# A change to a kernel

A Trainium2 kernel in raw Bass. Each change is traced through the code before it is run; then its result is given, and at the end why.

## The inputs

From the reference program:

~~~python
D_MODEL = 1024
BATCH = 1
SEQ = 128
DEPTH = 2
DEC_BATCH = 1
DEC_SEQ = 256
PAST_LEN = 128
GRID_W = 64
CHUNK = 128
EPS = 1e-6
A_GROUPS = 8
A_GROUP_DIM = 64
A_WIDTH = A_GROUPS * A_GROUP_DIM
B_HEADS = 8
B_QK_DIM = 64
B_V_DIM = 2 * B_QK_DIM
B_QK_WIDTH = B_HEADS * 2 * B_QK_DIM
B_WIDTH = B_HEADS * B_V_DIM
ROPE_THETA = 10000.0
ROPE_AXIS_DIM = B_QK_DIM // 2
ROPE_FREQS = ROPE_AXIS_DIM // 2
C_GROUPS = 4
C_GROUP_DIM = 128
C_WIDTH = C_GROUPS * C_GROUP_DIM
N_BRANCHES = 3
SPLIT_SIZES = (A_WIDTH, A_WIDTH, B_QK_WIDTH, B_QK_WIDTH, B_WIDTH, C_WIDTH, N_BRANCHES * D_MODEL)
IN_COLS = A_WIDTH * 2 + B_QK_WIDTH * 2 + B_WIDTH + C_WIDTH + N_BRANCHES * D_MODEL
N_EXPERTS = 16
N_EXPERT_GROUPS = 4
EXPERTS_PER_GROUP = N_EXPERTS // N_EXPERT_GROUPS
TOP_K = 2
D_EXPERT = 512
kernel_name = "hybrid_flow_prefix_diffattn_gmlp_fnet_moe"
_drawn_inputs = setup_inputs
def setup_inputs(seed: int = 0) -> dict:
    key = jax.random.key(seed)
    ks = iter(jax.random.split(key, 40))
    f32 = jnp.float32
    def nrm(shape, scale=1.0):
        return jax.random.normal(next(ks), shape, f32) * scale
    D = D_MODEL
    return {
        'x_prompt': nrm((BATCH, SEQ, D)),
        'x_sample': nrm((DEC_BATCH, DEC_SEQ, D)),
        'cache_k': nrm((DEC_BATCH, DEPTH, PAST_LEN, B_HEADS, 2 * B_QK_DIM)),
        'cache_v': nrm((DEC_BATCH, DEPTH, PAST_LEN, B_HEADS, B_V_DIM)),
        'c': nrm((DEC_BATCH, D)),
        'c_ctx': nrm((D,)),
        'w_mod': nrm((DEPTH, D, 6 * D), 0.1 * D ** -0.5),
        'b_mod': nrm((DEPTH, 6 * D), 0.02),
        'norm1_w': 1.0 + nrm((DEPTH, D), 0.02),
        'norm2_w': 1.0 + nrm((DEPTH, D), 0.02),
        'w_in': nrm((DEPTH, D, IN_COLS), D ** -0.5),
        'a_norm_w': 1.0 + nrm((DEPTH, A_WIDTH), 0.02),
        'a_w_s': nrm((DEPTH, A_GROUPS, CHUNK, CHUNK), CHUNK ** -0.5),
        'a_b_s': 1.0 + nrm((DEPTH, A_GROUPS, CHUNK), 0.1),
        'q_norm_w': 1.0 + nrm((DEPTH, B_QK_DIM), 0.02),
        'k_norm_w': 1.0 + nrm((DEPTH, B_QK_DIM), 0.02),
        'lambda_qk': nrm((DEPTH, 4, B_QK_DIM), 0.1),
        'subln_w': 1.0 + nrm((DEPTH, B_V_DIM), 0.02),
        'w_br_a': nrm((DEPTH, A_WIDTH, D), A_WIDTH ** -0.5),
        'w_br_b': nrm((DEPTH, B_WIDTH, D), B_WIDTH ** -0.5),
        'w_br_c': nrm((DEPTH, C_WIDTH, D), C_WIDTH ** -0.5),
        'w_out': nrm((DEPTH, D, D), D ** -0.5),
        'router_w': nrm((D, N_EXPERTS), D ** -0.5),
        'router_b': nrm((N_EXPERTS,), 0.01),
        'w_e_gate': nrm((DEPTH, N_EXPERTS, D, D_EXPERT), D ** -0.5),
        'w_e_up': nrm((DEPTH, N_EXPERTS, D, D_EXPERT), D ** -0.5),
        'w_e_down': nrm((DEPTH, N_EXPERTS, D_EXPERT, D), D_EXPERT ** -0.5),
    }
def setup_inputs(seed=0):
    import zlib
    import numpy as np
    out = dict(_drawn_inputs(seed))
    spreads = {}
    factors = {'cache_k': 3.346,
     'cache_v': 2.938,
     'norm1_w': 2.834,
     'norm2_w': 8.0,
     'a_norm_w': 8.0,
     'a_b_s': 8.0,
     'q_norm_w': 8.0,
     'k_norm_w': 2.8,
     'lambda_qk': 8.0,
     'subln_w': 8.0,
     'router_b': 6.254}
    for name, (base, spread) in spreads.items():
        noise = np.random.default_rng([zlib.crc32(name.encode()), seed]).standard_normal(out[name].shape)
        drawn = base * np.exp(spread * noise) if base else spread * noise
        out[name] = __import__('jax').numpy.asarray(drawn.astype(out[name].dtype))
    for name, factor in factors.items():
        out[name] = (out[name] * factor).astype(out[name].dtype)
    return out
~~~

## The kernel

This version passes the check below. Parts that the changes do not touch are left out, as marked.

~~~python
import math
import concourse.bass as bass
from concourse import mybir
F32 = mybir.dt.float32
F32R = mybir.dt.float32r
I32 = mybir.dt.int32
ACT = mybir.ActivationFunctionType
ALU = mybir.AluOpType
AX = mybir.AxisListType
P = 128
DEPTH = 2
D = 1024
NT = 3
T = NT * P
KD = D // P
W = 512
# ... lines 17 to 19 left out
DQ = 64
EPS = 1e-6
NE = 16
# ... lines 23 to 28 stand in the diff
W_IN_ORDER = [0, 1, 8, 2, 3, 4, 5, 6, 7]
BRANCHES = [("a", 0, 4), ("c", 2, 4), ("b", 1, 8)]
PAIRS_W_IN = 4 * len(W_IN_ORDER)
PAIRS_BR = sum(2 * (4 + s // 2) for _, _, s in BRANCHES)
PAIRS_OUT = 8
PAIRS_DENSE = PAIRS_W_IN + PAIRS_BR + PAIRS_OUT
# ... lines 35 to 43 stand in the diff
        USES.append(("gate", _g, _h, 4))
        USES.append(("br", _name, _h, _s // 2))
USES += [("out", 0, h, 4) for h in range(2)]
# ... lines 47 to 57 left out
R_NORM2 = R_MERGED + KD
R_BACK = R_NORM2 + KD
R_LOGITS = R_BACK + 4 * NT
# ... lines 61 to 67 stand in the diff
    acc_ready=len(USES), evac_act=N_IN + 6, evac_dve=8,
    v_sumsq=1, v_meansq=1, v_root=1, vn_done=1, ya_tok=1, ya_hi=4, ya_ready=4,
    yc_hi=4, yc_ready=4, dft_copied=4,
    qk_sumsq=6, qk_meansq=1, qk_root=1, qk_normed=1, rope_ready=1,
    lam_exp=1, lam_dot=1, lam_ready=1,
    qkT_acc=HEADS, qT_done=HEADS, kT_done=HEADS, score_acc=2 * HEADS, score_max=3 * HEADS,
    exp_done=3 * HEADS, diff_done=3 * HEADS, aT_acc=2 * HEADS, aT_copied=2 * HEADS,
# ... lines 75 to 86 stand in the diff
OVER_STEPS = dict(pe=14, act=10, dve=18, dma=16 * 6)
SLOT_BASE = 0
def build(nc, io):
    sems = {}
    def sem(name):
        if name not in sems:
            sems[name] = nc.alloc_semaphore(name)
        return sems[name]
    def at(name, l, k):
        return l * PER[name] + CREDIT.get(name, 0) + k
    top = [(nc.sbuf_base + 63) // 64 * 64]
    def place(name, shape, dt, offset=None):
        size = 4 * math.prod(shape[1:])
        if offset is None:
            offset = top[0]
            top[0] += (size + 31) // 32 * 32
        return nc.alloc_sbuf_tensor_at(name, shape, dt, offset=offset)
    def room(size):
        offset = top[0]
        top[0] += size
# ... lines 107 to 116 stand in the diff
    uv = place("uv", [P, NT, 2 * W], F32, r_uv)
    merged = place("merged", [P, NT, D], F32, r_uv)
    xn = place("xn", [P, NT, D], F32, r_uv)
    qk = place("qk", [P, HEADS, 2, NT, P], F32, r_qk)
    ybT = place("ybT", [P, HEADS, 2, T], F32R, r_qk)
# ... lines 122 to 147 left out
    eaT = place("eaT", [P, 2, 4, P], F32R, r_uv + 8192)
    h2 = place("h2", [P, 2, NT, D], F32R, r_qk)
    y = place("y", [P, NT, D], F32, r_vv)
    pick = place("pick", [P, NT, P], F32R, r_f)
    pickT = place("pickT", [P, 2, NT, P], F32R, r_f + 1536)
    oe = place("oe", [P, 2, D], F32R, r_ya)
    sg = place("sg", [P, W], F32, r_kc)
    ae = place("ae", [P, W], F32, r_kc + 2048)
# ... lines 156 to 158 left out
    iota = place("iota", [P, P], F32)
# ... lines 160 to 186 left out
    slot = place("slot", [P, NT, NE], F32)
    mask = place("mask", [P, NT, NE], F32)
    gate = place("gate", [P, NT, NE], F32)
# ... lines 190 to 192 left out
    ps = nc.alloc_psum_tensor("ps", [P, 8, W], F32)
# ... lines 194 to 197 left out
    w_eg = io["w_e_gate"].rearrange("l e k n -> (l e k) n")
    w_eu = io["w_e_up"].rearrange("l e k n -> (l e k) n")
    w_ed = io["w_e_down"].rearrange("l e k n -> (l e k) n")
    class Chain:
        def __init__(self, eng, name):
            self.eng, self.sem, self.n = eng, nc.alloc_semaphore(name), 0
        def link(self, ins):
            self.n += 1
            ins.then_inc(self.sem, 1)
            self.eng.wait_ge(self.sem, self.n)
    def over_at(eng, e, b, k):
        return e * (2 * OVER_STEPS[eng]) + ((b - 1) * OVER_STEPS[eng] + k)
    def second_pass(eng, l, turn):
        eng.wait_ge(sem("flag_ready"), at("flag_ready", l, 1))
        over = eng.value_load(flag[0:1, 0:1], min_val=0, max_val=1)
        with eng.If(over > 0):
            with eng.Fori(0, NE) as e:
                for b in (1, 2):
# ... lines 216 to 236 stand in the diff
        for t in range(NT):
            src = io["x_prompt"][0, :, :] if t == 0 else io["x_sample"][0, (t - 1) * P:t * P, :]
            sp.dma_start(x[:, t, :], src).then_inc(sem("x_in"), 16)
        for l in range(DEPTH):
# ... lines 241 to 245 left out
            for kind, which, half, pairs in USES:
                for k in range(pairs // 2):
                    if kind == "in":
                        load(l, c, w_in, l * D + k * W, which * W)
                    elif kind == "gate":
                        load(l, c, w_in, l * D + k * W, IN_COLS - 3 * D + which * D + half * W)
                    elif kind == "br":
                        load(l, c, w_br[which], l * pairs * 2 * P + k * W, half * W)
                    else:
# ... lines 255 to 267 stand in the diff
                    src = (w_eg, w_eg, w_eu, w_eu, w_ed, w_ed)[i]
                    row = (l * NE + e) * (D if i < 4 else W) + (i % 2 * W if i < 4 else 0)
                    col = 0 if i < 4 else (i % 2) * W
                    sp.dma_start(raw[:, 0, :, :], src[bass.ds(row, 4 * P), col:col + W].rearrange("(k p) n -> p k n", p=P)
                                 ).then_inc(sem(f"over_dma{l}"), 16)
            second_pass(sp, l, turn)
        sp.wait_ge(sem("x_ready"), at("x_ready", DEPTH - 1, 1))
        for t in range(NT):
            dst = io["y_prompt"][0, :, :] if t == 0 else io["y_sample"][0, (t - 1) * P:t * P, :]
            sp.dma_start(dst, x[:, t, :]).then_inc(sem("y_out"), 16)
        sp.wait_ge(sem("y_out"), 16 * NT)
    def tensor_program(pe):
        T3 = ((0, 0), (0, 1), (1, 0))
        def mm3(out, act_hl, w_hl, start, stop):
            for n, (i, j) in enumerate(T3):
                ins = pe.matmul(out, act_hl[i], w_hl[j], start=start and n == 0, stop=stop and n == 2)
            return ins
# ... lines 285 to 294 stand in the diff
        pe.wait_ge(sem("const_in"), 16 * N_CONST)
        transpose(ps[:, 0, 0:16], crow[:, :]).then_inc(sem("crow_acc"), 1)
        pe.sem_inc(sem("pair_used"), CREDIT["pair_used"])
        pe.wait_ge(sem("cs_ready"), 2)
        for l in range(DEPTH):
            for n in range(MOD_BLOCKS):
                if n >= 2:
                    pe.wait_ge(sem("modrow_done"), at("modrow_done", l, n - 1))
                elif l > 0:
                    pe.wait_ge(sem("comb_done"), at("comb_done", l - 1, 6 * NE))
                for q in range(4):
# ... lines 306 to 312 left out
                    last.then_inc(sem("pair_used"), 1)
# ... lines 314 to 359 left out
                            pe.wait_ge(sem("evac_dve"), at("evac_dve", l, prev + 1 - act_done(prev + 1)))
# ... lines 361 to 394 left out
                            pe.sem_inc(sem("pair_used"), 1)
                        else:
                            last.then_inc(sem("pair_used"), 1)
# ... lines 398 to 521 left out
            for t in range(NT):
                for half in range(2):
                    for s, src in enumerate((hTh, hTl)):
                        out = aux_start(r)
                        if r == R_BACK:
                            pe.wait_ge(sem("hT_ready"), at("hT_ready", l, 2 * KD))
# ... lines 528 to 543 left out
                    pe.matmul(out[:, t * NE:(t + 1) * NE], tri[:, 0 if s == t else 1, :], mask[:, s, :],
                              start=s == 0, stop=s == t)
            for s in range(NT):
# ... lines 547 to 622 stand in the diff
                def wait_dve(k):
                    pe.wait_ge(over_dve, over_at("dve", e, b, k))
                def chunk(i):
                    wait_dve(OVER_DVE[f"c{i}"])
                    for k in range(4):
                        s = (xeT if i < 4 else eaT)
# ... lines 629 to 633 left out
                wait_dve(OVER_DVE["pick"])
# ... lines 635 to 651 left out
                for c in range(6):
                    wait_dve(OVER_DVE["out_lo"] if c < 2 else OVER_DVE["part"] + c - 2)
# ... lines 654 to 658 left out
    def scalar_program(act):
        chain = Chain(act, "act_chain")
        link = chain.link
        def hi(l, p):
            c = p // 2
            act.wait_ge(landed[c % RAW], chunk_at(l, c))
            act.wait_ge(sem("pair_used"), at("pair_used", l, p - RING + 1))
            s = 2 * (p % 2)
            act.activation(wh[:, p % RING, :, :], raw[:, c % RAW, s:s + 2, :], ACT.Copy
                           ).then_inc(sem("hi_done"), 1)
# ... lines 669 to 671 left out
        for dst, src in const_loads():
            act.dma_start(dst, src).then_inc(sem("const_in"), 16)
        act.wait_ge(sem("const_in"), 16 * N_CONST)
        act.wait_ge(sem("crow_acc"), 1)
        act.activation(csil[:, :], ps[:, 0, 0:16], ACT.Silu).then_inc(sem("csil_done"), 1)
        act.wait_ge(sem("csil_done"), 1)
        for g in range(2):
            act.activation(cs[:, :, g], csil[:, 8 - 8 * g:16 - 8 * g], ACT.Copy).then_inc(sem("cs_hi"), 1)
        act.activation(rwh[:, :, :], rw[:, :, :], ACT.Copy).then_inc(sem("cs_hi"), 1)
        for l in range(DEPTH):
            act.wait_ge(sem("x_ready"), at("x_ready", l, 0))
# ... lines 683 to 744 left out
            done = [PAIRS_MOD + 3]
# ... lines 746 to 749 left out
            def evac(u):
                kind, which, half, _ = USES[u]
# ... lines 752 to 754 left out
                src = ps[:, base:base + NT, :]
# ... lines 756 to 849 left out
            for h in range(HEADS):
                act.wait_ge(sem("qkT_acc"), at("qkT_acc", l, h + 1))
                act.activation(qT[:, :], ps[:, 6, 0:T], ACT.Copy).then_inc(sem("qT_done"), 1)
                beside(1)
                for i, t in enumerate((1, 0, 2)):
                    act.wait_ge(sem("score_max"), at("score_max", l, 3 * h + max(i, 1) + 1))
                    for m in range(MAPS):
                        if t == 0:
                            out, src = e0[:, m, :], ps[:, 4 + m, T:4 * P]
                        else:
                            out, src = e12[:, t - 1, m, :], ps[:, (4 if t == 1 else 6) + m, 0:T]
# ... lines 861 to 896 left out
            for k in range(4, KD):
                split_hi(mT[:, 0, k, :], R_MERGED + k, "mT_hi", k)
            while done[0] < end + PAIRS_OUT:
                hi(l, done[0])
                done[0] += 1
            assert done[0] == PAIRS_MOD + PAIRS_DENSE
# ... lines 903 to 911 stand in the diff
                act.activation(h2[:, 0, i // 2, (i % 2) * W:(i % 2 + 1) * W], ps[:, 6 + r % 2, :], ACT.Copy
                               ).then_inc(sem("h2h_done"), 1)
# ... lines 914 to 948 stand in the diff
                    act.wait_ge(sem(f"over_pe{l}"), over_at("pe", e, b, k))
                def chunk(i):
                    act.wait_ge(sem(f"over_dma{l}"), over_at("dma", e, b, 16 * (i + 1)))
                    wait_pe(OVER_PE["gathered"] if i == 0 else OVER_PE[f"c{i - 1}"])
                    act.activation(wh[:, 0:2, :, :].rearrange("p r i n -> p (r i) n"), raw[:, 0, :, :], ACT.Copy
                                   ).then_inc(over_act, 1)
                wait_pe(OVER_PE["gathered"])
# ... lines 956 to 960 left out
                act.activation(sg[:, :], ps[:, 2, :], ACT.Silu).then_inc(over_act, 1)
# ... lines 962 to 971 left out
    def gpsimd_program(pool):
        for l in range(DEPTH):
            for p in range(PAIRS_MOD, PAIRS_MOD + PAIRS_DENSE):
                s = 2 * (p % 2)
                pool.wait_ge(sem("hi_done"), at("hi_done", l, p + 1))
                pool.tensor_tensor(wl[:, p % RING, :, :], raw[:, p // 2 % RAW, s:s + 2, :],
# ... lines 978 to 987 stand in the diff
            dve.wait_ge(sem("hi_done"), at("hi_done", l, p + 1))
            dve.tensor_tensor(wl[:, p % RING, :, :], raw[:, p // 2 % RAW, s:s + 2, :],
                              wh[:, p % RING, :, :].bitcast(F32), ALU.subtract).then_inc(sem("lo_dve"), 1)
# ... lines 991 to 997 left out
        for l in range(DEPTH):
# ... lines 999 to 1011 left out
            def norm_cols(which, r0):
                for k in range(KD + 1):
                    if k < KD:
                        r = r0 + k
                        dve.wait_ge(sem("aux_ready"), at("aux_ready", l, r + 1))
                        if k >= 2:
                            dve.wait_ge(sem("hT_ready"), at("hT_ready", l, which * KD + k - 1))
                        dve.tensor_scalar(full[:, k % 2, 0:P], aux(r)[:, 0:P], scl[:, which, k, 0:1],
                                          shf[:, which, k, 0:1], ALU.mult, ALU.add).then_inc(sem("aux_free0"), 1)
                        dve.tensor_scalar(full[:, k % 2, P:T], aux(r)[:, P:T], scl[:, which, k, 1:2],
                                          shf[:, which, k, 1:2], ALU.mult, ALU.add).then_inc(sem("full_done"), 1)
                        dve.wait_ge(sem("full_done"), at("full_done", l, which * KD + k + 1))
                        dve.sem_inc(sem("aux_free"), 1)
                    if k:
                        j = k - 1
                        dve.wait_ge(sem("hT_hi"), at("hT_hi", l, which * KD + j + 1))
                        dve.tensor_tensor(hTl[:, j, :], full[:, j % 2, :], hTh[:, j, :].bitcast(F32), ALU.subtract
                                          ).then_inc(sem("hT_ready"), 1)
            def split_lo(out, hi_part, r, name, n, ready):
# ... lines 1031 to 1034 left out
                dve.sem_inc(sem(ready), 1)
# ... lines 1036 to 1038 left out
            dve.tensor_reduce(lam[:, 0:2], lamv[:, 0:4:2, :], AX.X, ALU.add).then_inc(sem("lam_dot"), 1)
# ... lines 1040 to 1121 left out
            for s in range(2):
                for t in range(NT):
# ... lines 1124 to 1130 left out
                    else:
                        for j in range(2):
                            src = v.rearrange("p h (a j c) -> p h a j c", j=2, c=16)[:, :, :, 1 - j, :]
                            dst = tmp[:, :, :].rearrange("p h (a j c) -> p h a j c", j=2, c=16)[:, :, :, j, :]
# ... lines 1135 to 1145 left out
            def merge(n):
                u = FIRST_BR + 2 * n + 1
                base = 0 if u < FIRST_BR + 8 else 3 * (u % 2)
                half = n % 2
# ... lines 1150 to 1152 left out
                    dve.tensor_tensor(m, ps[:, base:base + NT, :], gs[:, :, :], ALU.mult).then_inc(sem("evac_dve"), 1)
                    dve.wait_ge(sem("evac_dve"), at("evac_dve", l, n + 1))
# ... lines 1155 to 1157 left out
                                      ).then_inc(sem("evac_dve"), 1)
                    dve.wait_ge(sem("evac_dve"), at("evac_dve", l, n + 1))
                    dve.tensor_tensor(m, m, gs[:, :, :], ALU.add).then_inc(sem("merged_done"), 1)
            dve.wait_ge(sem("lam_ready"), at("lam_ready", l, 1))
            for h in range(HEADS):
                dve.wait_ge(sem("qkT_acc"), at("qkT_acc", l, h + 1))
                dve.tensor_copy(kT[:, :], ps[:, 7, :]).then_inc(sem("kT_done"), 1)
                for i, t in enumerate((1, 0, 2)):
                    if t != 0:
                        dve.wait_ge(sem("score_acc"), at("score_acc", l, 2 * h + t))
                    if t == 0:
                        src = ps[:, 4:6, T:4 * P]
                    else:
                        b = 4 if t == 1 else 6
                        src = ps[:, b:b + 2, 0:T]
# ... lines 1173 to 1215 left out
            for half in range(2):
# ... lines 1217 to 1222 left out
                ins.then_inc(sem("evac_dve"), 1)
                dve.wait_ge(sem("evac_dve"), at("evac_dve", l, 7 + half))
# ... lines 1225 to 1231 left out
            for i in range(2 * NT):
# ... lines 1233 to 1235 left out
                dve.sem_inc(sem("aux_free"), 1)
# ... lines 1237 to 1240 left out
            dve.sem_inc(sem("h2_ready"), 1)
            dve.wait_ge(sem("score_done"), at("score_done", l, 1))
            dve.sem_inc(sem("aux_free"), 1)
# ... lines 1244 to 1265 left out
            dve.tensor_tensor(m48.rearrange("p (g i) -> p g i", i=EG), selv.rearrange("p (g i) -> p g i", i=EG),
                              grank.unsqueeze(2).to_broadcast([P, 12, EG]), ALU.mult).then_inc(sem("mask_done"), 1)
# ... lines 1268 to 1271 left out
            link(dve.tensor_tensor(gate[:, :, :], wgt.rearrange("p (t e) -> p t e", t=NT),
                                   den[:, 3:6].unsqueeze(2).to_broadcast([P, NT, NE]), ALU.mult))
            dve.wait_ge(sem("aux_ready"), at("aux_ready", l, R_SLOTS + 1))
            link(dve.scalar_tensor_tensor(slot[:, :, :].rearrange("p t e -> p (t e)"), aux(R_SLOTS)[:, 0:48], SLOT_BASE + 1.0, m48,
                                          ALU.add, ALU.mult))
            link(dve.tensor_scalar(slot[:, :, :], slot[:, :, :], -1.0, None, ALU.add))
            link(dve.tensor_reduce(cnt[:, 0:1], aux(R_SLOTS)[:, 48:64], AX.X, ALU.max))
# ... lines 1279 to 1340 stand in the diff
            def turn(e, b):
                over_dve = sem(f"over_dve{l}")
                def wait_act(k):
# ... lines 1344 to 1351 left out
                dve.tensor_scalar(cnt[:, 2:5], slot[:, :, bass.ds(e, 1)].rearrange("p t a -> p (t a)"),
                                  float(-P * b), None, ALU.add).then_inc(sem(f"over_col{l}"), 1)
# ... lines 1354 to 1359 left out
                wait_act(OVER_ACT["x_hi"])
                dve.tensor_tensor(xeT[:, 1, :, :], ps[:, 0:2, :].rearrange("p b (k n) -> p (b k) n", k=4),
                                  xeT[:, 0, :, :].bitcast(F32), ALU.subtract).then_inc(over_dve, 1)
# ... lines 1363 to 1368 left out
                dve.tensor_tensor(ae[:, :], ps[:, 3, :], sg[:, :], ALU.mult).then_inc(over_dve, 1)
                wait_act(OVER_ACT["a_hi"])
                dve.tensor_tensor(eaT[:, 1, :, :], ps[:, 7, :].rearrange("p (k n) -> p k n", k=4),
                                  eaT[:, 0, :, :].bitcast(F32), ALU.subtract).then_inc(over_dve, 1)
                chunk(4)
                chunk(5)
                wait_act(OVER_ACT["out_hi"])
# ... lines 1376 to 1378 left out
                for c in range(6):
                    t, half = c // 2, c % 2
                    dst = y[:, t, half * W:(half + 1) * W]
# ... lines 1382 to 1389 left out
            dve.tensor_tensor(x[:, :, :], x[:, :, :], y[:, :, :], ALU.add).then_inc(sem("x_ready"), 1)
# ... lines 1391 to 1446 left out
def kernel(**inputs):
# ... lines 1448 to 1455 left out
    for name, a in arrays.items():
        io[name] = nc.dram_tensor(name, a.shape, F32, kind="ExternalInput").ap()
    for name, shape in _OUTS:
        io[name] = nc.dram_tensor(name, shape, F32, kind="ExternalOutput").ap()
# ... lines 1460 to 1462 left out
~~~

## The check

Each version is built for the chip and then run in the instruction-level simulator with its race detector on. The run must end, and the outputs must be finite and agree with the reference within bounds. A version can fail by a data race, a semaphore race, a deadlock, NaN or inf, wrong values, a read of memory that it has not written, or a refusal by the build. The simulator fills memory that was never written with NaN and refuses most reads of bytes that still belong to an earlier tile.

## Change 1, to the kernel above

~~~diff
--- before.py
+++ after.py
@@ -23,6 +23,7 @@
 EG = 4
 RAW = 3
 RING = 3
+RING_MOE = 6
 LAM_INIT = [0.8 - 0.6 * math.exp(-0.3 * l) for l in range(DEPTH)]
 MOD_BLOCKS = 12
 PAIRS_MOD = 4 * MOD_BLOCKS
@@ -35,9 +36,12 @@
 PAIRS_EXPERT = 12
 PAIRS_MOE = PAIRS_EXPERT * NE
 PAIRS = PAIRS_MOD + PAIRS_DENSE + PAIRS_MOE
-PAIRS_DVE = PAIRS_MOD + PAIRS_MOE
+POOL_Q = (2, 5, 8)
+PAIRS_POOL = PAIRS_DENSE + len(POOL_Q) * NE
+PAIRS_DVE = PAIRS - PAIRS_POOL
 CHUNKS = PAIRS // 2
-assert PAIRS % RING == 0 and CHUNKS % RAW == 0 and PAIRS_EXPERT % RING == 0
+assert PAIRS % RING == 0 and CHUNKS % RAW == 0 and PAIRS_EXPERT % RING_MOE == 0
+assert (PAIRS_MOD + PAIRS_DENSE) % RING_MOE == 0 and (PAIRS_EXPERT // 2) % RAW == 0
 USES = [("in", b, 0, 4) for b in W_IN_ORDER]
 for _name, _g, _s in BRANCHES:
     for _h in range(2):
@@ -61,7 +65,7 @@
 R_SLOTS = R_LOGITS + 1
 AUX_ROUNDS = R_SLOTS + 1
 PER = dict(
-    pair_used=PAIRS, hi_done=PAIRS, lo_dve=PAIRS_DVE, lo_pool=PAIRS_DENSE,
+    pair_used=PAIRS, hi_done=PAIRS, lo_dve=PAIRS_DVE, lo_pool=PAIRS_POOL,
     mod_acc=MOD_BLOCKS, modrow_done=MOD_BLOCKS, mcol_acc=1, col_ready=1, gate_acc=8, gate_done=8,
     sumsq=2, meansq=2, root=2, xn_done=2, full_done=2 * KD, hT_hi=2 * KD, hT_ready=2 * KD,
     aux_ready=AUX_ROUNDS, aux_free=AUX_ROUNDS,
@@ -75,12 +79,12 @@
     o_acc=HEADS, o_copied=HEADS, o_sumsq=1, o_meansq=1, o_root=1, o_normed=1,
     yb_hi=HEADS, yb_ready=HEADS, merged_done=6, mT_hi=KD, mT_ready=KD, x_mid=1,
     h2h_done=2 * NT, h2_ready=1, score_done=1, mask_done=1, slot_done=1, flag_ready=1,
-    P_ready=NE, X_acc=NE, PT_acc=NE, PT_done=NE, xe_hi=NE, xe_ready=NE, gate_e=NE, up_e=NE, silu_done=NE,
-    a_done=NE, eT_acc=NE, eT_hi=NE, eT_ready=NE, down_e=NE, out_hi=NE, out_ready=NE,
+    pick_ready=NE, X_acc=NE, PT_acc=NE, PT_done=NE, xe_hi=NE, xe_ready=NE, silu_done=NE,
+    a_done=NE, eT_acc=NE, eT_hi=NE, eT_ready=NE, out_hi=NE, out_ready=NE,
     comb_acc=6 * NE, comb_done=6 * NE, y_zero=1, x_ready=1,
     small_in=16 * 9, cache_in=16 * 2, kv_out=16 * 2, dft_in=16 * 3,
 )
-CREDIT = dict(pair_used=RING, lo_dve=2 * RAW, x_ready=1)
+CREDIT = dict(pair_used=RING, x_ready=1)
 OVER_PE = dict(gathered=1, c0=2, c1=3, c2=4, c3=5, turned=6, c4=7, c5=8, part=9)
 OVER_ACT = dict(x_hi=1, c0=2, c1=3, c2=4, c3=5, silu=6, a_hi=7, c4=8, c5=9, out_hi=10)
 OVER_DVE = dict(pick=1, x_lo=2, pickT=3, c0=4, c1=5, c2=6, c3=7, a=8, a_lo=9, c4=10, c5=11, out_lo=12, part=13)
@@ -107,10 +111,15 @@
         return offset
     x = place("x", [P, NT, D], F32)
     raw = place("raw", [P, RAW, 4, W], F32)
+    wh_at = top[0]
     wh = place("wh", [P, RING, 2, W], F32R)
+    hTh = place("hTh", [P, KD, T], F32R)
+    wl_at = top[0]
     wl = place("wl", [P, RING, 2, W], F32R)
-    hTh = place("hTh", [P, KD, T], F32R)
     hTl = place("hTl", [P, KD, T], F32R)
+    assert 4 * KD * T == 4 * (RING_MOE - RING) * 2 * W
+    wxh = place("wxh", [P, RING_MOE, 2, W], F32R, wh_at)
+    wxl = place("wxl", [P, RING_MOE, 2, W], F32R, wl_at)
     gbc = place("gbc", [P, 2, 2, D], F32)
     r_uv, r_qk, r_vv, r_f = room(12288), room(24576), room(12288), room(6144)
     r_ya, r_yc, r_kc, r_z = room(12288), room(12288), room(8192), room(14336)
@@ -216,21 +225,42 @@
                     turn(e, b)
             eng.wait_ge(sem(f"over_dve{l}"), 2 * NE * OVER_STEPS["dve"])
         eng.end_ifs()
+    def expert_loop(eng, expert):
+        expert(0, 0, first=True)
+        for e in range(1, NE - 1, 2):
+            expert(e, 1)
+            expert(e + 1, 0)
+        expert(NE - 1, (NE - 1) % 2, last_one=True)
     landed = [sem(f"chunk_landed{i}") for i in range(RAW)]
     def chunk_at(l, c):
         return 16 * (l * (CHUNKS // RAW) + c // RAW + 1)
+    CHUNKS_EXPERT = PAIRS_EXPERT // 2
+    def pairs_by(l, e, q, pairs_kept):
+        kept = [i for i in range(PAIRS_EXPERT) if pairs_kept(i)]
+        return len(kept) * (e + q // PAIRS_EXPERT) + sum(1 for i in kept if i <= q % PAIRS_EXPERT)
+    def used_at(l, e, q):
+        return at("pair_used", l, PAIRS_MOD + PAIRS_DENSE + q + 1) + e * PAIRS_EXPERT
+    def lo_at(l, e, q):
+        pool = q % PAIRS_EXPERT in POOL_Q
+        n = pairs_by(l, e, q, lambda i: (i in POOL_Q) == pool)
+        return ("lo_pool", at("lo_pool", l, PAIRS_DENSE) + n) if pool else ("lo_dve", at("lo_dve", l, PAIRS_MOD) + n)
+    def expert_chunk_at(l, e, j):
+        return 16 * (l * (CHUNKS // RAW) + (PAIRS_MOD + PAIRS_DENSE) // 2 // RAW + j // RAW + 1) + e * (16 * (CHUNKS_EXPERT // RAW))
     def sync_program(sp):
+        def split(l, e, j):
+            for q in (2 * j, 2 * j + 1):
+                name, value = lo_at(l, e, q)
+                if q % 2 or q % PAIRS_EXPERT in POOL_Q or (q + 1) % PAIRS_EXPERT in POOL_Q:
+                    sp.wait_ge(sem(name), value)
         def load(l, c, src, row, col):
-            if not isinstance(c, int) or c >= RAW:
-                p = 2 * (c - RAW) + 2
-                if p <= PAIRS_MOD:
-                    sp.wait_ge(sem("lo_dve"), at("lo_dve", l, p))
-                elif p <= PAIRS_MOD + PAIRS_DENSE:
-                    sp.wait_ge(sem("lo_pool"), at("lo_pool", l, p - PAIRS_MOD))
-                else:
-                    sp.wait_ge(sem("lo_dve"), at("lo_dve", l, p - PAIRS_DENSE))
+            p = 2 * (c - RAW) + 2
+            if c < RAW:
+                if l > 0:
+                    split(l - 1, NE - 1, CHUNKS_EXPERT + c - RAW)
+            elif p <= PAIRS_MOD:
+                sp.wait_ge(sem("lo_dve"), at("lo_dve", l, p))
             else:
-                sp.wait_ge(sem("lo_dve"), at("lo_dve", l, 2 * (c - RAW) + 2))
+                sp.wait_ge(sem("lo_pool"), at("lo_pool", l, p - PAIRS_MOD))
             sp.dma_start(raw[:, c % RAW, :, :],
                          src[bass.ds(row, 4 * P), col:col + W].rearrange("(k p) n -> p k n", p=P)
                          ).then_inc(landed[c % RAW], 16)
@@ -255,13 +285,18 @@
                         load(l, c, w_out, l * D + k * W, half * W)
                     c += 1
             for e in range(NE):
-                for src in (w_eg, w_eu):
-                    for k in range(2):
-                        load(l, c, src, (l * NE + e) * D + k * W, 0)
-                        c += 1
-                for k in range(2):
-                    load(l, c, w_ed, (l * NE + e) * W, k * W)
-                    c += 1
+                for j in range(CHUNKS_EXPERT):
+                    if e == 0 and j < RAW:
+                        sp.wait_ge(sem("lo_pool"), at("lo_pool", l, PAIRS_DENSE + 2 * (j - RAW) + 2))
+                    else:
+                        split(l, e, j - RAW)
+                    if j < 4:
+                        src, row, col = (w_eg, w_eu)[j // 2], (l * NE + e) * D + j % 2 * W, 0
+                    else:
+                        src, row, col = w_ed, (l * NE + e) * W, (j - 4) * W
+                    sp.dma_start(raw[:, j % RAW, :, :],
+                                 src[bass.ds(row, 4 * P), col:col + W].rearrange("(k p) n -> p k n", p=P)
+                                 ).then_inc(landed[j % RAW], 16)
             def turn(e, b):
                 for i in range(6):
                     sp.wait_ge(sem(f"over_dve{l}"), over_at("dve", e, b, OVER_DVE["pick"] if i == 0 else OVER_DVE[f"c{i - 1}"]))
@@ -285,10 +320,8 @@
         def wait_pair(l, p):
             if p < PAIRS_MOD:
                 pe.wait_ge(sem("lo_dve"), at("lo_dve", l, p + 1))
-            elif p < PAIRS_MOD + PAIRS_DENSE:
+            else:
                 pe.wait_ge(sem("lo_pool"), at("lo_pool", l, p - PAIRS_MOD + 1))
-            else:
-                pe.wait_ge(sem("lo_dve"), at("lo_dve", l, p - PAIRS_DENSE + 1))
         def transpose(out, in_, **kw):
             n = in_.shape[0]
             return pe.transpose(out, in_, ident[0:n, 0:n])
@@ -547,76 +580,76 @@
                 last = pe.matmul(out[:, NT * NE:(NT + 1) * NE], tri[:, 1, :], mask[:, s, :],
                                  start=s == 0, stop=s == NT - 1)
             last.then_inc(sem("aux_ready"), 1)
-            def gather(e):
-                pe.wait_ge(sem("P_ready"), at("P_ready", l, e + 1))
-                if e == 0:
-                    pe.wait_ge(sem("h2_ready"), at("h2_ready", l, 1))
-                    pe.wait_ge(sem("evac_dve"), at("evac_dve", l, 8))
-                    pe.wait_ge(sem("slot_done"), at("slot_done", l, 1))
-                for k in range(KD):
-                    o = ps[:, k // 4, (k % 4) * P:(k % 4 + 1) * P]
+            def gather(e, half):
+                if half == 0:
+                    pe.wait_ge(sem("pick_ready"), at("pick_ready", l, 1) + e)
+                for k in range(4 * half, 4 * half + 4):
+                    o = ps[:, half, (k % 4) * P:(k % 4 + 1) * P]
                     for s in range(2):
                         for t in range(NT):
                             last = pe.matmul(o, h2[:, s, t, k * P:(k + 1) * P], pick[:, t, :],
                                              start=s == 0 and t == 0, stop=s == 1 and t == NT - 1)
-                last.then_inc(sem("X_acc"), 1)
-                if e >= 1:
-                    pe.wait_ge(sem("comb_done"), at("comb_done", l, 6 * (e - 1) + 0) if e == 1 else at("comb_done", l, 6 * (e - 1)))
+                if half:
+                    last.then_inc(sem("X_acc"), 1)
+            def turn_pick():
                 for t in range(NT):
                     last = transpose(ps[:, 6, t * P:(t + 1) * P], pick[:, t, :].bitcast(F32))
                 last.then_inc(sem("PT_acc"), 1)
-            def combine(e, c):
+            def combine(e, odd, c):
                 t, half = c // 2, c % 2
-                if c == 0:
-                    pe.wait_ge(sem("out_ready"), at("out_ready", l, e + 1))
-                    pe.wait_ge(sem("PT_done"), at("PT_done", l, min(e + 2, NE)))
-                elif c >= 2:
-                    pe.wait_ge(sem("comb_done"), at("comb_done", l, 6 * e + c - 1))
+                if c >= 2:
+                    pe.wait_ge(sem("comb_done"), at("comb_done", l, c - 1) + e * 6)
                 for s in range(2):
-                    last = pe.matmul(ps[:, 6 + c % 2, :], pickT[:, e % 2, t, :],
+                    last = pe.matmul(ps[:, 6 + c % 2, :], pickT[:, odd, t, :],
                                      oe[:, s, half * W:(half + 1) * W], start=s == 0, stop=s == 1)
                 last.then_inc(sem("comb_acc"), 1)
-            gather(0)
-            for e in range(NE):
-                p0 = PAIRS_MOD + PAIRS_DENSE + PAIRS_EXPERT * e
-                pe.wait_ge(sem("xe_ready"), at("xe_ready", l, e + 1))
+            def expert(e, odd, first=False, last_one=False):
+                pe.wait_ge(sem("xe_ready"), at("xe_ready", l, 1) + e)
                 for q in range(8):
-                    p = p0 + q
-                    wait_pair(l, p)
+                    name, value = lo_at(l, e, q)
+                    pe.wait_ge(sem(name), value)
                     for i in range(2):
                         k = 2 * (q % 4) + i
                         last = mm3(ps[:, 2 + q // 4, :], (xeT[:, 0, k, :], xeT[:, 1, k, :]),
-                                   (wh[:, p % RING, i, :], wl[:, p % RING, i, :]), start=k == 0, stop=k == KD - 1)
+                                   (wxh[:, q % RING_MOE, i, :], wxl[:, q % RING_MOE, i, :]), start=k == 0, stop=k == KD - 1)
                     last.then_inc(sem("pair_used"), 1)
-                    if e and q >= 2:
-                        combine(e - 1, q - 2)
-                    if q == 3:
-                        pe.wait_ge(sem("pair_used"), at("pair_used", l, p + 1))
-                        pe.sem_inc(sem("gate_e"), 1)
-                    if q == 7:
-                        pe.wait_ge(sem("pair_used"), at("pair_used", l, p + 1))
-                        pe.sem_inc(sem("up_e"), 1)
-                if e < NE - 1:
-                    gather(e + 1)
-                pe.wait_ge(sem("a_done"), at("a_done", l, e + 1))
-                if e:
-                    pe.wait_ge(sem("comb_done"), at("comb_done", l, 6 * e))
+                    if q >= 2 and not first:
+                        if q == 2:
+                            pe.wait_ge(sem("out_ready"), at("out_ready", l, 0) + e)
+                            pe.wait_ge(sem("PT_done"), at("PT_done", l, 1) + e)
+                        combine(e - 1, 1 - odd, q - 2)
+                if not last_one:
+                    gather(e + 1, 0)
+                pe.wait_ge(sem("a_done"), at("a_done", l, 1) + e)
+                if not first:
+                    pe.wait_ge(sem("comb_done"), at("comb_done", l, 0) + e * 6)
                 for k in range(4):
                     last = transpose(ps[:, 7, k * P:(k + 1) * P], ae[:, k * P:(k + 1) * P])
                 last.then_inc(sem("eT_acc"), 1)
-                pe.wait_ge(sem("eT_ready"), at("eT_ready", l, e + 1))
-                for q in range(4):
-                    p = p0 + 8 + q
-                    wait_pair(l, p)
+                if not last_one:
+                    gather(e + 1, 1)
+                    if first:
+                        pe.wait_ge(sem("PT_done"), at("PT_done", l, 1))
+                    turn_pick()
+                pe.wait_ge(sem("eT_ready"), at("eT_ready", l, 1) + e)
+                for q in range(8, PAIRS_EXPERT):
+                    name, value = lo_at(l, e, q)
+                    pe.wait_ge(sem(name), value)
                     for i in range(2):
                         k = 2 * (q % 2) + i
-                        last = mm3(ps[:, 4 + q // 2, :], (eaT[:, 0, k, :], eaT[:, 1, k, :]),
-                                   (wh[:, p % RING, i, :], wl[:, p % RING, i, :]), start=k == 0, stop=k == 3)
+                        last = mm3(ps[:, 4 + (q - 8) // 2, :], (eaT[:, 0, k, :], eaT[:, 1, k, :]),
+                                   (wxh[:, q % RING_MOE, i, :], wxl[:, q % RING_MOE, i, :]), start=k == 0, stop=k == 3)
                     last.then_inc(sem("pair_used"), 1)
-                pe.wait_ge(sem("pair_used"), at("pair_used", l, p + 1))
-                pe.sem_inc(sem("down_e"), 1)
+            pe.wait_ge(sem("h2_ready"), at("h2_ready", l, 1))
+            pe.wait_ge(sem("evac_dve"), at("evac_dve", l, 8))
+            pe.wait_ge(sem("slot_done"), at("slot_done", l, 1))
+            gather(0, 0)
+            gather(0, 1)
+            turn_pick()
+            expert_loop(pe, expert)
+            pe.wait_ge(sem("out_ready"), at("out_ready", l, NE))
             for c in range(6):
-                combine(NE - 1, c)
+                combine(NE - 1, (NE - 1) % 2, c)
             def turn(e, b):
                 over_dve = sem(f"over_dve{l}")
                 over_pe = sem(f"over_pe{l}")
@@ -903,9 +936,18 @@
             act.wait_ge(sem("x_mid"), at("x_mid", l, 1))
             norm_stats(1)
             norm_hi(1)
-            for i in range(3):
-                hi(l, done[0])
-                done[0] += 1
+            def expert_hi(e, q):
+                j = q // 2
+                act.wait_ge(landed[j % RAW], expert_chunk_at(l, e, j))
+                if isinstance(e, int) and e == 0 and q < RING:
+                    act.wait_ge(sem("pair_used"), used_at(l, e, q - RING))
+                elif not (isinstance(e, int) and e == 0 and q < RING_MOE):
+                    act.wait_ge(sem("pair_used"), used_at(l, e, q - RING_MOE))
+                s = 2 * (q % 2)
+                act.activation(wxh[:, q % RING_MOE, :, :], raw[:, j % RAW, s:s + 2, :], ACT.Copy
+                               ).then_inc(sem("hi_done"), 1)
+            for q in range(RING):
+                expert_hi(0, q)
             for i in range(2 * NT):
                 r = R_BACK + 2 * i
                 act.wait_ge(sem("aux_ready"), at("aux_ready", l, r + 1))
@@ -914,35 +956,33 @@
             act.wait_ge(sem("aux_ready"), at("aux_ready", l, R_LOGITS + 1))
             act.activation(s_r[:, :, :].rearrange("p t e -> p (t e)"), ps[:, 6 + R_LOGITS % 2, 0:NT * NE], ACT.Sigmoid
                            ).then_inc(sem("score_done"), 1)
-            def x_hi(e):
-                act.wait_ge(sem("X_acc"), at("X_acc", l, e + 1))
+            def gathered(e, odd):
+                act.wait_ge(sem("X_acc"), at("X_acc", l, 1) + e)
                 act.activation(xeT[:, 0, :, :], ps[:, 0:2, :].rearrange("p b (k n) -> p (b k) n", k=4), ACT.Copy
                                ).then_inc(sem("xe_hi"), 1)
-            def out_hi(e):
-                act.wait_ge(sem("down_e"), at("down_e", l, e + 1))
+                act.wait_ge(sem("PT_acc"), at("PT_acc", l, 1) + e)
+                act.activation(pickT[:, odd, :, :], ps[:, 6, 0:T].rearrange("p (t n) -> p t n", t=NT), ACT.Copy
+                               ).then_inc(sem("PT_done"), 1)
+            def expert(e, odd, first=False, last_one=False):
+                for q in range(4, 9):
+                    expert_hi(e, q)
+                act.wait_ge(sem("pair_used"), used_at(l, e, 3))
+                act.activation(sg[:, :], ps[:, 2, :], ACT.Silu).then_inc(sem("silu_done"), 1)
+                for q in range(9, 12 if last_one else 13):
+                    expert_hi(e, q)
+                act.wait_ge(sem("eT_acc"), at("eT_acc", l, 1) + e)
+                act.activation(eaT[:, 0, :, :], ps[:, 7, :].rearrange("p (k n) -> p k n", k=4), ACT.Copy
+                               ).then_inc(sem("eT_hi"), 1)
+                if not last_one:
+                    gathered(e + 1, 1 - odd)
+                    for q in range(13, 16):
+                        expert_hi(e, q)
+                act.wait_ge(sem("pair_used"), used_at(l, e, PAIRS_EXPERT - 1))
                 act.activation(oe[:, 0, :].rearrange("p (b n) -> p b n", b=2), ps[:, 4:6, :], ACT.Copy
                                ).then_inc(sem("out_hi"), 1)
-            x_hi(0)
-            for e in range(NE):
-                p0 = PAIRS_MOD + PAIRS_DENSE + PAIRS_EXPERT * e
-                if e:
-                    out_hi(e - 1)
-                for q in range(3, 8):
-                    hi(l, p0 + q)
-                act.wait_ge(sem("gate_e"), at("gate_e", l, e + 1))
-                act.activation(sg[:, :], ps[:, 2, :], ACT.Silu).then_inc(sem("silu_done"), 1)
-                for q in range(8, 11):
-                    hi(l, p0 + q)
-                if e < NE - 1:
-                    x_hi(e + 1)
-                act.wait_ge(sem("eT_acc"), at("eT_acc", l, e + 1))
-                act.activation(eaT[:, 0, :, :], ps[:, 7, :].rearrange("p (k n) -> p k n", k=4), ACT.Copy
-                               ).then_inc(sem("eT_hi"), 1)
-                hi(l, p0 + 11)
-                if e < NE - 1:
-                    for q in range(3):
-                        hi(l, p0 + PAIRS_EXPERT + q)
-            out_hi(NE - 1)
+            expert_hi(0, 3)
+            gathered(0, 0)
+            expert_loop(act, expert)
             def turn(e, b):
                 over_act = sem(f"over_act{l}")
                 def wait_pe(k):
@@ -978,10 +1018,24 @@
                                    wh[:, p % RING, :, :].bitcast(F32), ALU.subtract).then_inc(sem("lo_pool"), 1)
             pool.wait_ge(sem("h2_ready"), at("h2_ready", l, 1))
             pool.memset(y[:, :, :], 0.0).then_inc(sem("y_zero"), 1)
+            def make_pick(e):
+                for t in range(NT):
+                    ins = pool.tensor_scalar(pick[:, t, :], iota[:, :], slot[:, t, bass.ds(e, 1)], None, ALU.is_equal)
+                ins.then_inc(sem("pick_ready"), 1)
+            def expert(e, odd, first=False, last_one=False):
+                if not last_one:
+                    pool.wait_ge(sem("PT_acc"), at("PT_acc", l, 1) + e)
+                    make_pick(e + 1)
+                for q in POOL_Q:
+                    pool.wait_ge(sem("hi_done"), at("hi_done", l, PAIRS_MOD + PAIRS_DENSE + q + 1) + e * PAIRS_EXPERT)
+                    pool.tensor_tensor(wxl[:, q % RING_MOE, :, :], raw[:, q // 2 % RAW, 2 * (q % 2):2 * (q % 2) + 2, :],
+                                       wxh[:, q % RING_MOE, :, :].bitcast(F32), ALU.subtract).then_inc(sem("lo_pool"), 1)
+            pool.wait_ge(sem("slot_done"), at("slot_done", l, 1))
+            make_pick(0)
+            expert_loop(pool, expert)
     def vector_program(dve):
         chain = Chain(dve, "dve_chain")
         link = chain.link
-        dve.sem_inc(sem("lo_dve"), CREDIT["lo_dve"])
         dve.sem_inc(sem("x_ready"), 1)
         def lo(l, p):
             s = 2 * (p % 2)
@@ -1279,62 +1333,53 @@
             dve.tensor_scalar(flag[:, 0:1], cnt[:, 0:1], float(P - SLOT_BASE), None, ALU.is_gt).then_inc(sem("flag_ready"), 1)
             dve.sem_inc(sem("aux_free"), 1)
             dve.sem_inc(sem("slot_done"), 1)
-            def make_pick(e, b):
-                for t in range(NT):
-                    ins = dve.tensor_scalar(pick[:, t, :], iota[:, :], slot[:, t, e:e + 1], None, ALU.is_equal)
-                ins.then_inc(sem("P_ready"), 1)
+            def expert_lo(e, q):
+                if q % PAIRS_EXPERT in POOL_Q:
+                    return
+                dve.wait_ge(sem("hi_done"), at("hi_done", l, PAIRS_MOD + PAIRS_DENSE + q + 1) + e * PAIRS_EXPERT)
+                dve.tensor_tensor(wxl[:, q % RING_MOE, :, :], raw[:, q // 2 % RAW, 2 * (q % 2):2 * (q % 2) + 2, :],
+                                  wxh[:, q % RING_MOE, :, :].bitcast(F32), ALU.subtract).then_inc(sem("lo_dve"), 1)
             def gathered(e):
-                dve.wait_ge(sem("xe_hi"), at("xe_hi", l, e + 1))
+                dve.wait_ge(sem("xe_hi"), at("xe_hi", l, 1) + e)
                 dve.tensor_tensor(xeT[:, 1, :, :], ps[:, 0:2, :].rearrange("p b (k n) -> p (b k) n", k=4),
                                   xeT[:, 0, :, :].bitcast(F32), ALU.subtract).then_inc(sem("xe_ready"), 1)
-                dve.wait_ge(sem("PT_acc"), at("PT_acc", l, e + 1))
-                dve.tensor_copy(pickT[:, e % 2, :, :], ps[:, 6, 0:T].rearrange("p (t n) -> p t n", t=NT)
-                                ).then_inc(sem("PT_done"), 1)
             def out_lo(e):
-                dve.wait_ge(sem("out_hi"), at("out_hi", l, e + 1))
+                dve.wait_ge(sem("out_hi"), at("out_hi", l, 1) + e)
                 dve.tensor_tensor(oe[:, 1, :].rearrange("p (b n) -> p b n", b=2), ps[:, 4:6, :],
                                   oe[:, 0, :].bitcast(F32).rearrange("p (b n) -> p b n", b=2), ALU.subtract
                                   ).then_inc(sem("out_ready"), 1)
             def combine(e, c):
                 t, half = c // 2, c % 2
                 dst = y[:, t, half * W:(half + 1) * W]
-                dve.wait_ge(sem("comb_acc"), at("comb_acc", l, 6 * e + c + 1))
-                dve.scalar_tensor_tensor(dst, ps[:, 6 + c % 2, :], gate[:, t, e:e + 1], dst, ALU.mult, ALU.add
+                dve.wait_ge(sem("comb_acc"), at("comb_acc", l, c + 1) + e * 6)
+                dve.scalar_tensor_tensor(dst, ps[:, 6 + c % 2, :], gate[:, t, bass.ds(e, 1)], dst, ALU.mult, ALU.add
                                          ).then_inc(sem("comb_done"), 1)
-            dve.wait_ge(sem("flag_ready"), at("flag_ready", l, 1))
-            make_pick(0, 0)
-            p0 = PAIRS_MOD + PAIRS_DENSE
-            lo(l, p0)
-            lo(l, p0 + 1)
+            def expert(e, odd, first=False, last_one=False):
+                expert_lo(e, 3)
+                expert_lo(e, 4)
+                for c in range(6):
+                    if c < 5:
+                        expert_lo(e, 5 + c)
+                    if not first:
+                        combine(e - 1, c)
+                dve.wait_ge(sem("silu_done"), at("silu_done", l, 1) + e)
+                dve.wait_ge(sem("pair_used"), used_at(l, e, 7))
+                dve.tensor_tensor(ae[:, :], ps[:, 3, :], sg[:, :], ALU.mult).then_inc(sem("a_done"), 1)
+                expert_lo(e, 10)
+                dve.wait_ge(sem("eT_hi"), at("eT_hi", l, 1) + e)
+                dve.tensor_tensor(eaT[:, 1, :, :], ps[:, 7, :].rearrange("p (k n) -> p k n", k=4),
+                                  eaT[:, 0, :, :].bitcast(F32), ALU.subtract).then_inc(sem("eT_ready"), 1)
+                expert_lo(e, 11)
+                if not last_one:
+                    gathered(e + 1)
+                    for q in range(12, 15):
+                        expert_lo(e, q)
+                out_lo(e)
+            for q in range(3):
+                expert_lo(0, q)
             gathered(0)
             dve.wait_ge(sem("y_zero"), at("y_zero", l, 1))
-            for e in range(NE):
-                p0 = PAIRS_MOD + PAIRS_DENSE + PAIRS_EXPERT * e
-                if e < NE - 1:
-                    dve.wait_ge(sem("PT_acc"), at("PT_acc", l, e + 1))
-                    make_pick(e + 1, 0)
-                if e:
-                    out_lo(e - 1)
-                for q in range(2, 8):
-                    lo(l, p0 + q)
-                    if e:
-                        combine(e - 1, q - 2)
-                dve.wait_ge(sem("silu_done"), at("silu_done", l, e + 1))
-                dve.wait_ge(sem("up_e"), at("up_e", l, e + 1))
-                dve.tensor_tensor(ae[:, :], ps[:, 3, :], sg[:, :], ALU.mult).then_inc(sem("a_done"), 1)
-                for q in range(8, 10):
-                    lo(l, p0 + q)
-                if e < NE - 1:
-                    gathered(e + 1)
-                dve.wait_ge(sem("eT_hi"), at("eT_hi", l, e + 1))
-                dve.tensor_tensor(eaT[:, 1, :, :], ps[:, 7, :].rearrange("p (k n) -> p k n", k=4),
-                                  eaT[:, 0, :, :].bitcast(F32), ALU.subtract).then_inc(sem("eT_ready"), 1)
-                lo(l, p0 + 10)
-                lo(l, p0 + 11)
-                if e < NE - 1:
-                    lo(l, p0 + 12)
-                    lo(l, p0 + 13)
-            out_lo(NE - 1)
+            expert_loop(dve, expert)
             for c in range(6):
                 combine(NE - 1, c)
             dve.wait_ge(sem("comb_done"), at("comb_done", l, 6 * NE))
~~~

### Trace

1. Hunks in order.
   - Constants: `RING_MOE=6`, `POOL_Q=(2,5,8)`, new `PAIRS_POOL` and `PAIRS_DVE`.
   - `PER`/`CREDIT`: `lo_pool` grows, the `lo_dve` credit goes, `P_ready`, `gate_e`, `up_e` and `down_e` go, `pick_ready` appears.
   - Placement: order becomes wh, hTh, wl, hTl. `wxh` lies over wh+hTh and `wxl` over wl+hTl.
   - Helpers: `expert_loop`, `used_at`, `lo_at`, `expert_chunk_at`.
   - Sync: raw reuse through `split`, and a new expert load loop.
   - PE: gather in halves (banks 0, 1), `turn_pick` (bank 6), combine (6/7), eT (7), down (4/5).
   - ACT: `expert_hi`, and the pickT copy taken over from DVE.
   - Pool: `make_pick`, and the lo parts of q=2,5,8.
   - DVE: the remaining lo parts, reordered, without pick or the pickT copy.

2. Counts. Dense pairs are 36+40+8=84 and mod pairs 48, so experts start at pair 132. 132%6=0, and chunk 66 is 22 rounds of RAW=3. `PAIRS_POOL`=84+48=132. `PAIRS`=324, so `PAIRS_DVE`=192=48+9*16. `lo_at(l,0,3)` gives lo_dve 48+3 (kept 0,1,3), and DVE's third expert increment is q=3. `lo_at(l,1,2)` gives lo_pool 84+3+1. Negative q=-6 gives `q//12=-1` and remainder 6, the previous expert's index. The counts agree.

3. Layout. wh is 3*2*512*4=12288 bytes, and hTh is 8*384*4=12288. The six-slot view needs 24576, exactly both. Total space is unchanged.
   - Is hTh still being read when wxh slot 3 is first written? `expert_hi(0,3)` has no pair_used wait, but it follows ACT's wait on `aux_ready` R_LOGITS+1. That increment is on PE after the transposes and logits that read hTh/hTl, and the Trainium skill (TensorE) says matmuls complete in program order.
   - wxl slots 3..5 are written only after `hi_done` of q=3 and later, so the same wait covers hTl. Slots 0..2: `used_at(0,q-3)` names dense pairs 129..131, whose p%3 is 0,1,2. This closes.

4. Return to layer 1. hTh, hTl, wh and wl are rewritten after `x_ready`, which follows DVE's `comb_done` 6*NE. Every expert matmul precedes the last combine on PE, so the six-slot readers are finished.

5. raw reuse. Load j waits for the lo parts of j-3. Trip j=3, e=0: `split` j=0 waits on q=1 only, but q=0 and q=1 are both DVE, so one count covers both. j=5 covers j=2: q=4 is waited on because q+1 is in POOL_Q, then q=5. Chunk j=4 names q=8 (pool) and q=9 (DVE). For e=0, j=0..2, lo_pool 80, 82, 84 cover the last dense chunks. In layer 1, c=0..2 uses `split(0,15,3..5)`. Each lo follows its hi, so ACT's read is covered too. `landed` for e=1, j=0 is 16*(22+1)+32, and for j=6 of e=0 it is 16*(22+2+1): both 400. With l=0 the first three loads wait for nothing, which matches the dropped credit of 6.

6. Does pick get overwritten early, and does Pool see slot? `make_pick(0)` waits `slot_done`; the last slot write goes through `link`, which waits for its completion before the sequencer-only `sem_inc`. The flag write may still be in flight, but Pool does not read it. `make_pick(e+1)` waits `PT_acc` e+1, after PE's gathers and transposes of pick(e). pick, iota and slot are SBUF, legal for GpSimd. Each core writes and reads its own partitions; its last instruction follows the other two on that core.

7. PSUM, e=0. PE waits evac_dve 8 and slot_done, then fills banks 0 and 1 and bank 6. ACT reads 0 and 1 after X_acc 1, then 6 after PT_acc 1; DVE reads 0 and 1 after xe_hi. PE takes q0..7 after xe_ready 1. gather(1,0) to bank 0 is therefore after both readers. `turn_pick` to bank 6 waits PT_done 1 in the first trip.

8. Middle trip e=5. Combine(4,0) writes bank 6 after out_ready 5 and PT_done 6: the pick transposes of expert 5 are already copied. Combine(4,1) writes bank 7, free since eT_ready 5 preceded down(4). c=2 waits comb_done 25, which is combine(4,0). eT into bank 7 waits comb_done 30; `turn_pick` into 6 follows that wait. Bank 2 is rewritten by expert 5 after a_done 5, which followed silu. Banks 4/5 are rewritten after out_ready 5. No two engines share a bank without an order between them.

9. SBUF tiles at e=5. pickT parity: ACT writes `1-odd` (0) for expert 6 after PT_acc 7, and combine(4) read slot 0 before that on PE. xeT[:,0] waits X_acc 7, after q0..7 of expert 5. eaT[:,0] waits eT_acc, after down(4). oe[:,0] waits pair 11, after combine(4). sg waits pair 3, whose PE trip follows a_done 5. ae waits pair 7, after the eT transposes of expert 4. The removed gate_e, up_e and down_e are replaced by `used_at` 3, 7 and 11, increments on the matmuls themselves; `at` includes the credit 3 that PE posts.

10. Could the new orders form a cycle? ACT: hi 4..8, silu, hi 9..12, eT, gathered, hi 13..15, out. DVE: lo 3,4,6, combine0 and 1, and so on.
   - lo 9 stands before combine(e-1,4) and needs hi 9, which needs silu, which needs pair 3. PE reaches q3 needing only combine 0 issued; combine 2 comes at q4 and needs comb_done of c=0, which DVE issues before lo 6.
   - hi 12 needs pair 6. PE's way to q6 needs comb_done of c=1, issued by DVE ahead of lo 7, so it does not need hi 12.
   - hi 12 also needs chunk 6, whose load waits lo 6,7: both are before the ae step.
   - hi 15 needs pair 9, reached after eT_ready, which DVE issues after lo 10; hi 10 came before eT on ACT.
   - out_lo waits out_hi, which needs pair 11 and so lo 11, already issued. Pool's q=2 for e needs PT_acc e+1, produced during expert e-1.
   No cycle.

11. First and last trips. e=0 has no combine, and DVE's y waits y_zero. e=15: hi stops at 11, Pool makes no pick, and PE skips gathers. The final combines wait out_ready 16; PT_done 16 was awaited at q2 of e=15. pickT slot 1 is right. y is re-added by combine(e,c) after PE's comb_done 6e wait, so DVE's own read-after-write is ordered through PE.

12. hi_done order: ACT issues 0..2, 3, 4..8, 9..12, 13..15, then the next expert's 4..8 (16..20): consecutive, so every count names its pair. Increments of lo_pool, lo_dve, pick_ready and PT_done each come from one engine.

13. Weighing. Nothing found stays open. The riskiest new access is wxh slot 3 over hTh, closed by ACT's wait on `aux_ready` at R_LOGITS+1 ahead of `expert_hi(0, 3)`. Residual doubt lies in left-out lines, such as xeT's placement and other readers in r_f. The forecast is a pass.

Verdict before the run: it passes the check (chance of passing: 87 in 100).

### Result

The version passed the check.

## Why change 1 passed

A near version read memory that it had not written, or went out of bounds:

~~~text
RuntimeError: Attempt to read data for sbuf tensor wxh_55 (id: 12) accessed memory that's potentially conflicting with
  - wh_51 (line 107, 
~~~

From that version to this one:

~~~diff
--- before.py
+++ after.py
@@ -937,7 +937,16 @@
             norm_stats(1)
             norm_hi(1)
-            for i in range(3):
-                hi(l, done[0])
-                done[0] += 1
+            def expert_hi(e, q):
+                j = q // 2
+                act.wait_ge(landed[j % RAW], expert_chunk_at(l, e, j))
+                if isinstance(e, int) and e == 0 and q < RING:
+                    act.wait_ge(sem("pair_used"), used_at(l, e, q - RING))
+                elif not (isinstance(e, int) and e == 0 and q < RING_MOE):
+                    act.wait_ge(sem("pair_used"), used_at(l, e, q - RING_MOE))
+                s = 2 * (q % 2)
+                act.activation(wxh[:, q % RING_MOE, :, :], raw[:, j % RAW, s:s + 2, :], ACT.Copy
+                               ).then_inc(sem("hi_done"), 1)
+            for q in range(RING):
+                expert_hi(0, q)
             for i in range(2 * NT):
                 r = R_BACK + 2 * i
@@ -948,12 +957,4 @@
             act.activation(s_r[:, :, :].rearrange("p t e -> p (t e)"), ps[:, 6 + R_LOGITS % 2, 0:NT * NE], ACT.Sigmoid
                            ).then_inc(sem("score_done"), 1)
-            def expert_hi(e, q):
-                j = q // 2
-                act.wait_ge(landed[j % RAW], expert_chunk_at(l, e, j))
-                if not (isinstance(e, int) and 12 * e + q < RING_MOE):
-                    act.wait_ge(sem("pair_used"), used_at(l, e, q - RING_MOE))
-                s = 2 * (q % 2)
-                act.activation(wxh[:, q % RING_MOE, :, :], raw[:, j % RAW, s:s + 2, :], ACT.Copy
-                               ).then_inc(sem("hi_done"), 1)
             def gathered(e, odd):
                 act.wait_ge(sem("X_acc"), at("X_acc", l, 1) + e)
~~~

The easiest place to break is the hand-over from `wh` to `wxh`, two names for the same bytes: `wxh` is placed at `wh_at`, so `wxh` slots 0 to 2 are the `wh` slots. In the expert part before the second pass, DVE, Pool and PE read only `wxh`. The deciding rule comes from the message: the simulator refuses most reads of bytes under one name while another name's write still holds them.

The near version filled expert 0's first three pairs with `hi(l, done[0])`, which writes `wh[:, p % RING, :, :]`. Its run refused a read of `wxh` as conflicting with `wh`. The reader is likely `expert_lo(0, 0)` on DVE; the message does not name the instruction.

This version runs `for q in range(RING): expert_hi(0, q)`, which writes `wxh`. The added branch `act.wait_ge(sem("pair_used"), used_at(l, e, q - RING))` keeps the protection that `hi` gave: for q=0 both wait for 132-3+1=130 pairs plus the credit, which covers dense pair 129, and q=1 and q=2 cover pairs 130 and 131 in the same way, so PE has finished with each before its slot is reused. The near version's `expert_hi` had no `pair_used` wait for expert 0's q below 6; moving the calls without this branch would drop that wait and leave those slots to the earlier `x_mid` wait, whose producer is in left-out lines (not run).

On a chip. No chip run of this version is shown, and a pass in the simulator leaves that open.

The trace in hindsight. The forecast was right, but the place that the near version's run exposed was reached only in part. Step 3 decided it: it shows the shared bytes and the `used_at(0,q-3)` wait, with dense pairs 129..131 recounted correctly. It never asks under which name slots 0 to 2 are written before they are read as `wxh`. Step 13 ranks slot 3 over `hTh` as the riskiest access; that access is sound, but the near version fell at the `wh`/`wxh` naming. One detail of step 10 is false: it lists DVE's order as lo 3, 4, 6 and then combine 0 and 1, but in `expert` the call `combine(e - 1, 0)` stands before `expert_lo(e, 6)`. The step's own argument uses the right order, so its finding of no cycle stands. Step 3 rests partly on left-out lines for the last `hTh` and `hTl` reads, and step 13 admits doubt about left-out placements. The pass settles both doubts for the simulator.

To carry over. When a second tensor is laid over an existing ring at the same address, check that every slot read under the new name was last written under that name, including the warm-up writes before the loop, and that those writes keep the old ring's wait.
